# Transformer encoder layer with windowed and memory attention and gated output

A Trainium2 kernel in raw Bass, and a series of changes to it. Each change is traced through the code, then its result is given.

Each engine runs its own instruction stream, with a `Fori` over 4 blocks of 512 tokens and 64 unrolled steps per block, one weight chunk per step (on the sync engine 32 steps of two chunks). The sync engine loads weights into `raw`. The scalar engine copies each chunk to a high part in the 4-deep ring `ws`, the vector engine (GPSIMD for chunks 32 to 47) subtracts to get the low part, and the tensor engine accumulates high and low products in four `acc` banks. Attention units run in half-step slots: scores in `sc`, exponentials and normalisation in `ps`, transposes through `tp` into `pT`, and the PV product in `yb`, whose two halves are added into `y`. Semaphores order all of it, and `Count.at` turns each per-block count into a running total.

## The inputs

The reference program's inputs, by name, type and shape:

~~~text
x: float32 [1, 2048, 1024]
mem: float32 [1, 256, 1024]
norm_g: float32 [1, 1024]
mem_q_norm_g: float32 [1, 64]
w_out: float32 [1, 1280, 1024]
a_w_in: float32 [1, 1024, 2816]
a_q_norm_g: float32 [1, 64]
a_k_norm_g: float32 [1, 64]
a_sink: float32 [1, 16]
b_w_in: float32 [0, 1024, 4624]
b_f_bias: float32 [0, 16]
b_q_norm_g: float32 [0, 64]
b_k_norm_g: float32 [0, 64]
c_w_in: float32 [0, 1024, 3584]
c_pw_bias: float32 [0, 2048]
c_dw_w: float32 [0, 31, 1024]
c_dw_bias: float32 [0, 1024]
c_ln_g: float32 [0, 1024]
c_ln_b: float32 [0, 1024]
d_w_in: float32 [0, 1024, 4608]
d_q_norm_g: float32 [0, 64]
d_k_norm_g: float32 [0, 64]
d_rel_bias: float32 [0, 16, 192]
mem_norm_g: float32 [1024]
mem_w_kv: float32 [1024, 512]
mem_k_norm_g: float32 [64]
~~~

## The kernel

This version passes the check below. Parts that the changes do not touch are left out, as marked.

~~~python
from contextlib import ExitStack
import concourse.bass as bass
from concourse import mybir
F32 = mybir.dt.float32
F32R = mybir.dt.float32r
BF16 = mybir.dt.bfloat16
ALU = mybir.AluOpType
ACT = mybir.ActivationFunctionType
AX = mybir.AxisListType
P = 128
D_MODEL, SEQ, N_MEM = 1024, 2048, 256
HD = 64
CHUNK = 64
N_HEADS, KV_HEADS, MEM_HEADS = 16, 2, 4
EPS = 1e-6
BLOCK = 512
BLOCKS = SEQ // BLOCK
TILES = BLOCK // P
KT = D_MODEL // P
YT = (N_HEADS + MEM_HEADS) // 2
PAIRS = N_HEADS // 2
CPB = BLOCK // CHUNK
BIG = 3.0e38
# ... lines 24 to 26 left out
STEPS = 64
LEAD = 3
WRING = 4
YRING = 3
UNITS = STEPS // 2
A_ENDS = (7, 15, 23)
G_ENDS = {27: (0, 2), 35: (2, 4), 43: (6, 4)}
O_ENDS = {53: 0, 63: 1}
FINALS = (*A_ENDS, *G_ENDS, *O_ENDS)
PRO_CHUNKS = KT
MEM_UNITS = 8
WIN_UNITS = 16
N_UNITS = MEM_UNITS + WIN_UNITS
T_LAG, PV_LAG = 2, 3
SLOTS = {}
for i in range(MEM_UNITS + PV_LAG):
    SLOTS[2 * 13 + 2 * i] = (0, MEM_UNITS, i)
for i in range(WIN_UNITS + PV_LAG):
    SLOTS[2 * 28 + round(i * 31 / (WIN_UNITS + PV_LAG - 1))] = (MEM_UNITS, WIN_UNITS, i)
def stage(half_step, lag):
    if half_step not in SLOTS:
        return []
    first, units, i = SLOTS[half_step]
    return [first + i - lag] if 0 <= i - lag < units else []
MEM_UNIT = ((0, 0), (1, 0), (1, 1), (0, 1), (2, 0), (3, 0), (3, 1), (2, 1))
PT_SLOT = [(0, 1, 2, 1)[u % 4] if u < MEM_UNITS else u % 2 for u in range(N_UNITS)]
PV_UNITS = [u for u in range(N_UNITS) if u >= MEM_UNITS or u % 2 == 1]
MEM_PVS = MEM_UNITS // 2
TP_AT = {(23, 1): ("r", 0, 0)}
# ... lines 56 to 61 left out
TP_ORDER = sorted(TP_AT)
TP_INDEX = {key: i for i, key in enumerate(TP_ORDER)}
TP_OF = {TP_AT[key]: TP_INDEX[key] for key in TP_ORDER}
TP_HI = {}
# ... lines 66 to 68 left out
PRO_TP = 2
X_SPLIT = {46 + 2 * k: k for k in range(KT)}
X_SQUARE = {2: 0, 3: 1, 4: 2, 5: 3}
Y_GATE = {38: 0, 39: 1, **{42 + k: k for k in range(2, YT)}}
def banks(n):
    return sum(2 if e == 27 else 4 for e in FINALS if e <= n)
def bank_free(n, t):
    return {A_KV: ("o_done", t - 3), A_Q0: ("u_raw", t + 1), A_Q1: ("u_raw", 4 + t + 1), G_0: ("u_raw", 8 + t + 1),
            G_1: ("g_raw", t + 1) if t < 2 else ("u_raw", 8 + t + 1), G_2: ("g_raw", 2 + t + 1),
            O_0: ("g_raw", 6 + t + 1), O_1: ("o_done", t + 1)}[n]
POOL_LO = range(32, 48)
class Count:
    def __init__(self, sem, per, base):
        self.sem, self.per, self.base = sem, per, base
    def at(self, turn, n):
        return turn * self.per + (self.base + n)
def encoder_layer(nc, x, xT, mem, memT, w_in, w_gate0, w_out, w_kv, norm_gains, gains, sink, ident_d, alibi, out):
    ctx = ExitStack()
    with ctx:
        def sb(name, shape, dt=F32):
            return ctx.enter_context(nc.sbuf_tensor(name, shape, dt))
        def count(name, per, base):
            return Count(ctx.enter_context(nc.semaphore(name)), per, base)
# ... lines 92 to 130 left out
        den = sb("den", [P, 3, 4])
        dtot = sb("dtot", [P, 3, 4])
        rinv = sb("rinv", [P, 3, 4])
        acc = [ctx.enter_context(nc.psum_tensor(f"acc{i}", [P, 512], F32)) for i in range(TILES)]
        tp = [ctx.enter_context(nc.psum_tensor(f"tp{i}", [P, 512], F32)) for i in range(2)]
        sc = ctx.enter_context(nc.psum_tensor("sc", [P, 512], F32))
        yb = ctx.enter_context(nc.psum_tensor("yb", [P, 512], F32))
        raw_full = [count(f"raw_full{i}", 16 * UNITS // 2, 16) for i in range(2)]
        w_hi = count("w_hi", STEPS, PRO_CHUNKS)
        w_lo = count("w_lo", STEPS - len(POOL_LO), PRO_CHUNKS)
        w_lo_pool = count("w_lo_pool", len(POOL_LO), 0)
        step_done = count("step_done", STEPS - len(FINALS), PRO_CHUNKS - 2)
        acc_done = count("acc_done", 30, 4)
        nat_full = [count(f"nat_full{i}", 16, 16) for i in range(TILES)]
        xraw_full = [count(f"xraw_full{i}", 64, 0) for i in range(2)]
        xT_full = [count(f"xT_full{i}", 0, 16) for i in range(4)]
        memT_full = [count(f"memT_full{i}", 0, 16) for i in range(4)]
        mem_full = [count(f"mem_full{i}", 0, 16) for i in range(2)]
        kv_full = [count(f"kv_full{i}", 0, 16) for i in range(2)]
        x_hi = count("x_hi", KT, 2 * KT)
# ... lines 151 to 186 left out
        stored = count("stored", 128, 64)
        gx_full = count("gx_full", 0, 16)
        bias_full = count("bias_full", 0, 48)
        const = count("const", 0, 48)
        ready = count("ready", 0, 0)
        def step_over(b, n):
            if n in FINALS or n == -1:
                return acc_done, acc_done.at(b, banks(n))
            return step_done, step_done.at(b, sum(m not in FINALS for m in range(n + 1)))
        def lo_done(b, c):
            turns, c = divmod(c, STEPS)
            who = w_lo_pool if c in POOL_LO else w_lo
            return who, who.at(b, turns * who.per + sum((m in POOL_LO) == (c in POOL_LO) for m in range(c + 1)))
        block = ctx.enter_context(nc.Block())
        def w_unit(u):
            if u < 12:
                return w_in[u // 4, :, (u % 4) * 1024:(u % 4 + 1) * 1024]
            if u < 14:
                return w_gate0[:, (u - 12) * 1024:(u - 11) * 1024]
            if u < 22:
                return w_in[3 + (u - 14) // 4, :, ((u - 14) % 4) * 1024:((u - 14) % 4 + 1) * 1024]
            return w_out[(u - 22) // 5, :, ((u - 22) % 5) * 1024:((u - 22) % 5 + 1) * 1024]
        def x_tok(t):
            return y[:, 2 * t:2 * t + 2, :].rearrange("p a b -> p (a b)")
        def mem_tok(t):
            return (u_tok[:, 2:4, :], y[:, 8:10, :])[t].rearrange("p a b -> p (a b)")
        def mem_feat(k):
            return (xraw[:, k // 2, :] if k < 4 else gate[:, 6 + k // 2, :])[:, (k % 2) * 256:(k % 2 + 1) * 256]
        def kv_unit(u):
            return raw[:, u, :] if u < 2 else res[:, 2 * (u - 2):2 * (u - 1), :].rearrange("p a b -> p (a b)")
        def kv_chunk(c):
            return kv_unit(c // 2)[:, (c % 2) * 512:(c % 2 + 1) * 512]
        def kv_landed(c):
            return raw_full[c // 2] if c < 4 else kv_full[c // 2 - 2]
        y_lows = xraw[:, 0, :]
        def heads(ap):
            return ap.rearrange("p (h d) -> p h d", d=HD)
        def raw_chunk(c):
            return raw[:, (c // 2) % 2, (c % 2) * 512:(c % 2 + 1) * 512]
        @block.sync
        def _(sp):
            def load(dst, src, signal):
                sp.dma_start(dst, src).then_inc(signal.sem, 16)
            for i in range(2):
                load(xraw[:, i, :], memT[:, i * 512:(i + 1) * 512], memT_full[i])
                load(raw[:, i, :], w_kv[:, i * 1024:(i + 1) * 1024], raw_full[i])
                if i == 0:
                    load(gx[:].rearrange("p a b -> p (a b)"), norm_gains, gx_full)
                load(gate[:, 8 + i, :], memT[:, (2 + i) * 512:(3 + i) * 512], memT_full[2 + i])
            for i in range(2):
                load(mem_tok(i), mem[i * P:(i + 1) * P, :], mem_full[i])
                load(kv_unit(2 + i), w_kv[:, (2 + i) * 1024:(3 + i) * 1024], kv_full[i])
            for dst, src in ((ident[:], ident_d), (gn[:], gains), (snk[:], sink)):
                load(dst, src, const)
            for i in range(4):
                load(gate[:, 2 * i:2 * i + 2, :].rearrange("p a b -> p (a b)"),
                     xT[0, :, i * 1024:(i + 1) * 1024], xT_full[i])
                if i < 2:
                    sp.wait_ge(w_lo.sem, 2 * i + 2)
                    load(raw[:, i, :], w_unit(i), raw_full[i])
            for t in range(TILES):
                load(x_tok(t), x[t * P:(t + 1) * P, :], nat_full[t])
            for i in range(3):
                load(bias[:, i], alibi[:, i], bias_full)
            with sp.Fori(0, BLOCKS) as b:
                for u in range(UNITS):
                    split = lo_done(b, 2 * u + 1)
                    sp.wait_ge(split[0].sem, split[1])
                    sp.dma_start(raw[:, u % 2, :], w_unit((u + 2) % UNITS)).then_inc(raw_full[u % 2].sem, 16)
                    if u >= 22 and (u - 22) < KT:
                        k = u - 22
                        sp.wait_ge(x_lo.sem, x_lo.at(b, k - 1))
                        if k == 0:
                            sp.wait_ge(y_free.sem, y_free.at(b, len(PV_UNITS)))
                        sp.dma_start(xraw[:, k % 2, :], xT[bass.ds(b + 1, 1), :, k * 512:(k + 1) * 512].rearrange(
                            "a p n -> (a p) n")).then_inc(xraw_full[k % 2].sem, 16)
                    if u in (23, 30):
                        o = (23, 30).index(u)
                        sp.wait_ge(stored.sem, stored.at(b, 64 * o))
                        sp.dma_start(res[:], x[bass.ds(b * BLOCK, BLOCK), o * 512:(o + 1) * 512].rearrange(
                            "(t p) n -> p t n", p=P)).then_inc(res_full.sem, 16)
                    if u == UNITS - 1:
                        sp.wait_ge(y_lo.sem, y_lo.at(b, 2 * YT))
                        for t in range(TILES):
                            sp.dma_start(x_tok(t), x[bass.ds(b * BLOCK + (BLOCK + t * P), P), :]).then_inc(
                                nat_full[t].sem, 16)
                    if u in (28, 31):
                        o = (28, 31).index(u)
                        for t in range(TILES):
                            sp.wait_ge(o_done.sem, o_done.at(b, 4 * o + t + 1))
                            sp.dma_start(out[bass.ds(b * BLOCK + t * P, P), o * 512:(o + 1) * 512],
                                         res[:, t, :]).then_inc(stored.sem, 16)
            sp.wait_ge(stored.sem, stored.at(BLOCKS, 0))
            for i in range(2):
                sp.wait_ge(raw_full[i].sem, raw_full[i].at(BLOCKS, 16))
            for t in range(TILES):
                sp.wait_ge(nat_full[t].sem, nat_full[t].at(BLOCKS, 0))
        @block.gpsimd
        def _(pool):
            pool.memset(zeros[:], 0.0).then_inc(ready.sem, 1)
            pool.memset(half[:], -0.5).then_inc(ready.sem, 1)
            pool.memset(kTe[:, 0, 1, :], 0.0).then_inc(ready.sem, 1)
            pool.memset(ones[:], 1.0).then_inc(ready.sem, 1)
            pool.sem_inc(stored.sem, 64)
            pool.sem_inc(o_done.sem, 4)
            def power(out_, in_):
                return pool.tensor_tensor(out_, in_, half[:, 0:in_.shape[1]], ALU.pow)
            def x_power(col, val):
                pool.wait_ge(x_var.sem, val)
                power(xr[:, col:col + 1], xvar[:, col:col + 1]).then_inc(x_r.sem, 1)
            pool.wait_ge(ready.sem, 4)
            x_power(4, 1)
            x_power(5, 2)
            for t in range(2):
                pool.wait_ge(u_var.sem, t + 1)
                power(ur[:, t, 0:4], uvar[:, t, 0:4]).then_inc(u_r.sem, 1)
            with pool.Fori(0, BLOCKS) as b:
                for n in range(STEPS):
                    if n + LEAD in POOL_LO:
                        c = n + LEAD
                        pool.wait_ge(w_hi.sem, w_hi.at(b, c + 1))
                        pool.tensor_tensor(ws[:, c % WRING, 1, :], raw_chunk(c), ws[:, c % WRING, 0, :].bitcast(F32),
                                           ALU.subtract).then_inc(w_lo_pool.sem, 1)
                    for u in stage(2 * n, 1) + stage(2 * n + 1, 1):
                        pool.wait_ge(p_rinv.sem, p_rinv.at(b, u + 1))
                        segs = 2 if u < MEM_UNITS else 4
                        pv = ps[:, u % 3, :].rearrange("p (s k) -> p s k", s=segs)
                        pool.tensor_tensor(pv, pv, rinv[:, u % 3, 0:segs].unsqueeze(2).to_broadcast(
                            [P, segs, 512 // segs]), ALU.mult).then_inc(p_norm.sem, 1)
                    for s, e in enumerate(A_ENDS):
                        if n in (e + 1, e + 2):
                            for t in (2 * (n - e - 1), 2 * (n - e - 1) + 1):
                                pool.wait_ge(u_var.sem, u_var.at(b, 4 * s + t + 1))
                                power(ur[:, t, :], uvar[:, t, :]).then_inc(u_r.sem, 1)
                    if n in X_SQUARE:
                        k = X_SQUARE[n]
                        x_power(k, x_var.at(b, k + 1))
                    if n in Y_GATE:
                        k = Y_GATE[n]
                        pool.wait_ge(y_free.sem, y_free.at(b, MEM_PVS if k < 2 else len(PV_UNITS)))
                        pool.wait_ge(g_done.sem, g_done.at(b, k + 1))
                        pool.tensor_tensor(y[:, k, :], y[:, k, :], gate[:, k, :], ALU.mult).then_inc(y_prod.sem, 1)
        @block.scalar
        def _(act):
            def hi_of_chunk(c, src, landed, how_many, over):
                act.wait_ge(landed.sem, how_many)
                if over is not None:
                    act.wait_ge(over[0].sem, over[1])
                act.activation(ws[:, c % WRING, 0, :], src, ACT.Copy).then_inc(w_hi.sem, 1)
            def x_square(col, src, landed, how_many, before):
                act.wait_ge(landed.sem, how_many)
                if before is not None:
                    act.wait_ge(x_sq.sem, before)
                act.activation(tmp[:].rearrange("p a b -> p (a b)"), src, ACT.Square, scale=D_MODEL ** -0.5,
                               accum_out=xss[:, col:col + 1]).then_inc(x_sq.sem, 1)
            def x_hi_part(k, cols, src, g, wait, value):
                act.wait_ge(wait.sem, value)
                return act.activation(xnT[:, 0, k, cols], src, ACT.Copy, scale=gx[:, g, k:k + 1])
            def kv_hi(c):
                over = None if c < 4 else (acc_done, 2) if c == 7 else (step_done, c - 3)
                hi_of_chunk(c, kv_chunk(c), kv_landed(c), 16, over)
# ... lines 348 to 357 left out
            for t in range(2):
                act.wait_ge(acc_done.sem, t + 1)
                act.activation(u_tok[:, t, 0:256], acc[t][:, 0:256], ACT.Copy, scale=xr[:, 4 + t:5 + t]).then_inc(u_raw.sem, 1)
                act.wait_ge(u_raw.sem, t + 1)
                act.activation(tmp[:, t, 0:256], u_tok[:, t, 0:256], ACT.Square, scale=HD ** -0.5).then_inc(u_sq.sem, 1)
            kv_hi(6)
            kv_hi(7)
            for k in range(KT):
                if k % 2 == 0:
                    over = (acc_done, 4) if k == 6 else (step_done, 4 + k // 2)
                    act.wait_ge(over[0].sem, over[1])
                x_hi_part(k, slice(0, 512), gate[:, k, :], 0, xT_full[k // 2], 16).then_inc(x_hi.sem, 1)
                if k < LEAD:
                    hi_of_chunk(k, raw_chunk(k), raw_full[k // 2], 32, (step_done, k + 4))
                if k == 0:
                    for t in range(2):
                        act.wait_ge(acc_done.sem, 3 + t)
                        act.activation(mv[:, t, :, 0:HD], heads(acc[2 + t][:, 0:256]), ACT.Copy,
                                       scale=xr[:, 4 + t:5 + t]).then_inc(v_hi.sem, 1)
            def exponentials(b, u):
                r = u % 3
                segs = 2 if u < MEM_UNITS else 4
                w = 512 // segs
                act.wait_ge(sc_neg.sem, sc_neg.at(b, u + 1))
                for s in range(segs):
                    last = act.activation(ps[:, r, s * w:(s + 1) * w], ps[:, r, s * w:(s + 1) * w], ACT.Exp,
                                          bias=nmax[:, r, s:s + 1], scale=-1.0, accum_out=den[:, r, s:s + 1])
                if u >= MEM_UNITS:
                    act.wait_ge(sk_arg.sem, sk_arg.at(b, u - MEM_UNITS + 1))
                    last = act.activation(esk[:, r, :], dsk[:, r, :], ACT.Exp)
                last.then_inc(p_exp.sem, 1)
            def y_low(b, u):
                act.wait_ge(y_full.sem, y_full.at(b, PV_UNITS.index(u) + 1))
                if u < MEM_UNITS:
                    for hp in range(2):
                        last = act.activation(y_lows[64 * hp:64 * hp + 64, 0:256],
                                              yb[64:128, hp * 256:(hp + 1) * 256], ACT.Copy)
                else:
                    g = (u - MEM_UNITS) % 2
                    last = act.activation(y_lows[64 * g:64 * g + 64, :], yb[64:128, :], ACT.Copy)
                last.then_inc(y_half.sem, 1)
            with act.Fori(0, BLOCKS) as b:
                for n in range(STEPS):
                    c = n + LEAD
                    landed = raw_full[(c // 2) % 2]
                    hi_of_chunk(c, raw_chunk(c), landed, landed.at(b, 16 * (c // 4 + 1)), step_over(b, c - WRING))
                    if n in X_SQUARE:
                        k = X_SQUARE[n]
                        if k == 0:
                            act.wait_ge(u_ss.sem, u_ss.at(b, 0))
                        x_square(k, x_tok(k), nat_full[k], nat_full[k].at(b, 0), x_sq.at(b, k))
                    if n in X_SPLIT:
                        k = X_SPLIT[n]
                        x_hi_part(k, slice(0, 512), xraw[:, k % 2, :], 0, xraw_full[k % 2],
                                  xraw_full[k % 2].at(b, 16 * (k // 2 + 1))).then_inc(x_hi.sem, 1)
                    for half_ in range(2):
                        for u in stage(2 * n + half_ - 1, PV_LAG):
                            if u in PV_UNITS:
                                y_low(b, u)
                        key = (n, 2 * half_ + 1)
                        if key in TP_HI:
                            i = TP_AT[key][1]
                            act.wait_ge(tp_full.sem, tp_full.at(b, TP_INDEX[key] + 1))
                            act.activation(pT[:, PT_SLOT[i], 0, :], tp[TP_INDEX[key] % 2][:], ACT.Copy).then_inc(tp_hi.sem, 1)
                        for u in stage(2 * n + half_, 0):
                            exponentials(b, u)
                        if n - 1 in G_ENDS and 2 * half_ < G_ENDS[n - 1][1]:
                            k0 = G_ENDS[n - 1][0]
                            for t in (2 * half_, 2 * half_ + 1):
                                act.wait_ge(g_raw.sem, g_raw.at(b, k0 + t + 1))
                                act.activation(u_tok[:, t, :] if k0 else tmp[:, t, :], gate[:, k0 + t, :],
                                               ACT.Tanh).then_inc(g_th.sem, 1)
                        if n in A_ENDS:
                            s = A_ENDS.index(n)
                            if (s, half_) == (0, 0):
                                act.wait_ge(x_r.sem, x_r.at(b, TILES))
                            for t in (2 * half_, 2 * half_ + 1):
                                act.wait_ge(acc_done.sem, acc_done.at(b, 4 * s + t + 1))
                                act.activation(u_tok[:, t, :], acc[t][:], ACT.Copy,
                                               scale=xr[:, t:t + 1]).then_inc(u_raw.sem, 1)
                    if O_0 - 2 <= n < STEPS - 2:
                        i = n + 2 - O_0
                        over = step_over(b, n - 1)
                        act.wait_ge(y_prod.sem, y_prod.at(b, min(i, YT - 1) + 1))
                        act.wait_ge(over[0].sem, over[1])
                        act.activation(ys[:, i % YRING, 0, :], y[:, i % YT, :], ACT.Copy).then_inc(y_hi.sem, 1)
                    for s, e in enumerate(A_ENDS):
                        if n in (e + 1, e + 2):
                            for t in (2 * (n - e - 1), 2 * (n - e - 1) + 1):
                                if s == 0:
                                    act.activation(vO[:, t, :, 0:HD], heads(u_tok[:, t, P:2 * P]), ACT.Copy).then_inc(v_hi.sem, 1)
                                act.wait_ge(u_ss.sem, u_ss.at(b, 4 * s + t - 1))
                                act.activation(tmp[:, t % 2, :], u_tok[:, t, :], ACT.Square,
                                               scale=HD ** -0.5).then_inc(u_sq.sem, 1)
                    if n in A_ENDS:
                        act.wait_ge(u_raw.sem, u_raw.at(b, 4 * A_ENDS.index(n) + 4))
        @block.vector
        def _(dve):
            def lo_of_chunk(c, src, val):
                dve.wait_ge(w_hi.sem, val)
                dve.tensor_tensor(ws[:, c % WRING, 1, :], src, ws[:, c % WRING, 0, :].bitcast(F32),
                                  ALU.subtract).then_inc(w_lo.sem, 1)
            def x_mean(col, val):
                dve.wait_ge(x_sq.sem, val)
                dve.tensor_scalar(xvar[:, col:col + 1], xss[:, col:col + 1], EPS, None, ALU.add).then_inc(x_var.sem, 1)
            def x_lo_part(k, cols, src, g, val):
                dve.wait_ge(x_hi.sem, val)
                dve.scalar_tensor_tensor(out=xnT[:, 1, k, cols], in0=src, scalar=gx[:, g, k:k + 1],
                                         in1=xnT[:, 0, k, cols].bitcast(F32), op0=ALU.mult,
                                         op1=ALU.subtract).then_inc(x_lo.sem, 1)
            def head_squares(t, heads, sq_val, ss_val):
                dve.wait_ge(u_sq.sem, sq_val)
                dve.tensor_reduce(uss[:, t, 0:heads], tmp[:, t % 2, 0:heads * HD].rearrange("p (h d) -> p h d", d=HD),
                                  AX.X, ALU.add).then_inc(u_ss.sem, 1)
                dve.wait_ge(u_ss.sem, ss_val)
                dve.tensor_scalar(uvar[:, t, 0:heads], uss[:, t, 0:heads], EPS, None, ALU.add).then_inc(u_var.sem, 1)
            def scale_heads(t, h0, h1):
                v = u_tok[:, t, h0 * HD:h1 * HD].rearrange("p (h d) -> p h d", d=HD)
                return dve.tensor_tensor(v, v, ur[:, t, h0:h1].unsqueeze(2).to_broadcast([P, h1 - h0, HD]), ALU.mult)
            def kv_lo(c):
                lo_of_chunk(c, kv_chunk(c), c + 1)
# ... lines 479 to 488 left out
            dve.tensor_scalar(nsnk[:], snk[:], -1.0, None, ALU.mult).then_inc(ready.sem, 1)
            dve.tensor_scalar(gn[:, 0:2], gn[:, 0:2], HD ** -0.5, None, ALU.mult).then_inc(ready.sem, 1)
            dve.tensor_copy(vE[64:128, 0, :, :].rearrange("p a b -> p (a b)"), zeros[64:128, :]).then_inc(halo.sem, 1)
            dve.wait_ge(ready.sem, 6)
# ... lines 493 to 499 left out
            for k in range(KT):
# ... lines 501 to 503 left out
                if k == 0:
                    for t in range(2):
                        dve.wait_ge(v_hi.sem, t + 1)
                        dve.scalar_tensor_tensor(out=mv[:, t, :, HD:], in0=heads(acc[2 + t][:, 0:256]),
                                                 scalar=xr[:, 4 + t:5 + t], in1=mv[:, t, :, 0:HD].bitcast(F32), op0=ALU.mult,
                                                 op1=ALU.subtract).then_inc(v_lo.sem, 1)
                if k == 1:
                    for t in range(2):
                        dve.wait_ge(tp_full.sem, t + 1)
                        dve.tensor_scalar(mkT[:, :, t * P:(t + 1) * P],
                                          tp[t][:, 0:256].rearrange("p (k t) -> p k t", k=2), gn[:, 3:4], None,
                                          ALU.mult).then_inc(tp_free.sem, 1)
            def scores(b, u):
                r = u % 3
                if u < MEM_UNITS:
                    for s in range(2):
                        last = dve.tensor_tensor_reduce(
                            ps[:, r, s * 256:(s + 1) * 256], sc[:, s * 256:(s + 1) * 256], zeros[:], -1.0, BIG,
                            ALU.add, ALU.min, nmax[:, r, s:s + 1])
                    last.then_inc(sc_neg.sem, 1)
                    return
                c, g = (u - MEM_UNITS) // 2, (u - MEM_UNITS) % 2
                table = 2 if c == 0 else c % 2
                for s in range(4):
                    pair = 4 * g + s
                    last = dve.tensor_tensor_reduce(
                        ps[:, r, s * P:(s + 1) * P], sc[:, s * P:(s + 1) * P], bias[:, table, pair, :], -1.0,
                        nsnk[:, pair:pair + 1], ALU.add, ALU.min, nmax[:, r, s:s + 1])
                last.then_inc(sc_neg.sem, 1)
                dve.wait_ge(sc_neg.sem, sc_neg.at(b, u + 1))
                dve.tensor_tensor(dsk[:, r, :], nmax[:, r, :], nsnk[:, 4 * g:4 * g + 4],
                                  ALU.subtract).then_inc(sk_arg.sem, 1)
            def denominators(b, u):
                r = u % 3
                segs = 2 if u < MEM_UNITS else 4
                dve.wait_ge(p_exp.sem, p_exp.at(b, u + 1))
                if u >= MEM_UNITS:
                    dve.tensor_tensor(dtot[:, r, :], den[:, r, :], esk[:, r, :], ALU.add).then_inc(d_sum.sem, 1)
                    dve.wait_ge(d_sum.sem, d_sum.at(b, u - MEM_UNITS + 1))
                total = den if u < MEM_UNITS else dtot
                dve.reciprocal(rinv[:, r, 0:segs], total[:, r, 0:segs]).then_inc(p_rinv.sem, 1)
            def tp_event(b, n, place):
                key = (n, place)
                if key not in TP_INDEX:
                    return
                kind, s, t = TP_AT[key]
                bank = tp[TP_INDEX[key] % 2]
                if kind == "p":
                    dve.wait_ge(tp_hi.sem, tp_hi.at(b, TP_HI[key] + 1))
                    dve.tensor_tensor(pT[:, PT_SLOT[s], 1, :], bank[:], pT[:, PT_SLOT[s], 0, :].bitcast(F32),
                                      ALU.subtract).then_inc(tp_free.sem, 1)
                    return
                dve.wait_ge(tp_full.sem, tp_full.at(b, TP_INDEX[key] + 1))
                if kind == "r":
                    dve.tensor_scalar(rbc[:], bank[:], 0.5, None, ALU.mult).then_inc(tp_free.sem, 1)
                elif s == 0:
                    dve.tensor_scalar(kTo[:, t, :], bank[:, 0:P], gn[:, 2:3], None, ALU.mult)
                    dve.tensor_scalar(kTe[:, t, 0, :], bank[:, 0:CHUNK], gn[:, 2:3], None, ALU.mult)
                    if t == TILES - 1:
                        dve.wait_ge(halo.sem, halo.at(b, 0))
                    dve.tensor_scalar(kTe[:, t + 1, 1, :], bank[:, CHUNK:P], gn[:, 2:3], None, ALU.mult)
                    dve.tensor_scalar(mqT[:, :, t * P:(t + 1) * P], bank[:, P:3 * P].rearrange("p (k t) -> p k t", k=2),
                                      gn[:, 1:2], None, ALU.mult).then_inc(tp_free.sem, 1)
                else:
                    j0 = 4 * (s - 1)
                    for cc in range(2):
                        last = dve.tensor_scalar(qT[:, 2 * t + cc, j0:j0 + 4, :],
                                                 bank[:].rearrange("p (j c q) -> p j c q", c=2, q=CHUNK)[:, :, cc, :],
                                                 gn[:, 0:1], None, ALU.mult)
                    last.then_inc(tp_free.sem, 1)
            def y_out(b, u):
                dve.wait_ge(y_half.sem, y_half.at(b, PV_UNITS.index(u) + 1))
                if u < MEM_UNITS:
                    t, a = min(MEM_UNIT[u - 1], MEM_UNIT[u])
                    for hp in range(2):
                        h = slice(64 * hp, 64 * hp + 64)
                        last = dve.tensor_tensor(y[h, a, t * P:(t + 2) * P], yb[0:64, hp * 256:(hp + 1) * 256],
                                                 y_lows[h, 0:256], ALU.add)
                else:
                    c, g = (u - MEM_UNITS) // 2, (u - MEM_UNITS) % 2
                    h = slice(64 * g, 64 * g + 64)
                    last = dve.tensor_tensor(y[h, 2:10, c * CHUNK:(c + 1) * CHUNK],
                                             yb[0:64, :].rearrange("p (j q) -> p j q", q=CHUNK),
                                             y_lows[h, :].rearrange("p (j q) -> p j q", q=CHUNK), ALU.add)
                last.then_inc(y_free.sem, 1)
            def attention(b, n, half_):
                hs = 2 * n + half_
                for u in stage(hs, 0):
                    if u == MEM_UNITS:
                        dve.wait_ge(bias_full.sem, 48)
                    dve.wait_ge(sc_full.sem, sc_full.at(b, u + 1))
                for u in stage(hs, 1):
                    denominators(b, u)
                early = bool(stage(hs, 0) and stage(hs, 1))
                if early:
                    scores(b, stage(hs, 0)[0])
                for u in stage(hs - 1, PV_LAG):
                    if u in PV_UNITS:
                        y_out(b, u)
                if half_ == 0 and n + LEAD not in POOL_LO:
                    lo_of_chunk(n + LEAD, raw_chunk(n + LEAD), w_hi.at(b, n + LEAD + 1))
                tp_event(b, n, 2 * half_)
                for u in stage(hs, 0):
                    if not early:
                        scores(b, u)
                accumulator(b, n, 2 * half_)
                tp_event(b, n, 2 * half_ + 1)
                accumulator(b, n, 2 * half_ + 1)
            def accumulator(b, n, t):
                if n in G_ENDS and t < G_ENDS[n][1]:
                    k = G_ENDS[n][0] + t
                    dve.wait_ge(acc_done.sem, acc_done.at(b, 12 + k + 1))
                    dve.tensor_tensor(gate[:, k, :], acc[t][:], rbc[:], ALU.mult).then_inc(g_raw.sem, 1)
                if n in O_ENDS:
                    o = O_ENDS[n]
                    if t == 0:
                        dve.wait_ge(res_full.sem, res_full.at(b, 16 * (o + 1)))
                    dve.wait_ge(acc_done.sem, acc_done.at(b, 22 + 4 * o + t + 1))
                    dve.tensor_tensor(res[:, t, :], acc[t][:], res[:, t, :], ALU.add).then_inc(o_done.sem, 1)
            def silu(b, n, half_):
                if n - 2 in G_ENDS and 2 * half_ < G_ENDS[n - 2][1]:
                    k0 = G_ENDS[n - 2][0]
                    for t in (2 * half_, 2 * half_ + 1):
                        dve.wait_ge(g_th.sem, g_th.at(b, k0 + t + 1))
                        dve.scalar_tensor_tensor(out=gate[:, k0 + t, :], in0=u_tok[:, t, :] if k0 else tmp[:, t, :],
                                                 scalar=1.0, in1=gate[:, k0 + t, :], op0=ALU.add,
                                                 op1=ALU.mult).then_inc(g_done.sem, 1)
            with dve.Fori(0, BLOCKS) as b:
                for n in range(STEPS):
# ... lines 633 to 640 left out
                    for s, e in enumerate(A_ENDS):
                        if n in (e + 1, e + 2):
                            for t in (2 * (n - e - 1), 2 * (n - e - 1) + 1):
                                head_squares(t, 8, u_sq.at(b, 4 * s + t + 1), u_ss.at(b, 4 * s + t + 1))
                                if s == 0:
                                    dve.wait_ge(v_hi.sem, v_hi.at(b, t + 1))
                                    dve.tensor_tensor(vO[:, t, :, HD:], heads(u_tok[:, t, P:2 * P]),
                                                  vO[:, t, :, 0:HD].bitcast(F32), ALU.subtract).then_inc(v_lo.sem, 1)
                        if n in (e + 2, e + 3):
                            for t in (2 * (n - e - 2), 2 * (n - e - 2) + 1):
# ... lines 651 to 656 left out
                    if n == A_ENDS[0] + 6:
# ... lines 658 to 661 left out
                        dve.tensor_copy(vE[64:128, 1:].rearrange("p t a d -> p (t a d)"),
                                        vO[64:128].rearrange("p t a d -> p (t a d)").bitcast(F32)).then_inc(v_even.sem, 1)
                    if n in X_SQUARE:
                        k = X_SQUARE[n]
# ... lines 666 to 671 left out
                    if O_0 - 2 <= n < STEPS - 2:
                        i = n + 2 - O_0
                        dve.wait_ge(y_hi.sem, y_hi.at(b, i + 1))
                        dve.tensor_tensor(ys[:, i % YRING, 1, :], y[:, i % YT, :], ys[:, i % YRING, 0, :].bitcast(F32),
                                          ALU.subtract).then_inc(y_lo.sem, 1)
                    if n == 48:
                        dve.wait_ge(y_full.sem, y_full.at(b, len(PV_UNITS)))
                        dve.tensor_copy(bias[:, 2], bias[:, 0])
                        dve.tensor_copy(vE[64:128, 0], vE[64:128, TILES].bitcast(F32))
                        dve.tensor_copy(kTe[:, 0, 1, :], kTe[:, TILES, 1, :]).then_inc(halo.sem, 1)
        @block.tensor
        def _(pe):
            PASSES = ((0, 0), (0, 1), (1, 0))
            for c in range(PRO_CHUNKS):
                pe.wait_ge(w_lo.sem, c + 1)
                if c < 4:
                    pe.wait_ge(x_lo.sem, 2 * c + 2)
# ... lines 689 to 731 left out
            def p_transposes(b, u, bank):
                pe.wait_ge(p_norm.sem, p_norm.at(b, u + 1))
                for j in range(4):
                    i = (j % 2) * 2 + j // 2 if u < MEM_UNITS else j
                    last = pe.transpose(bank[:, j * P:(j + 1) * P], ps[:, u % 3, i * P:(i + 1) * P], ident[:])
                return last
            def pv(b, u):
# ... lines 739 to 759 left out
                last.then_inc(y_full.sem, 1)
            def tp_event(b, n, place):
                key = (n, place)
                if key not in TP_INDEX:
                    return
                kind, i, h = TP_AT[key]
                index = TP_INDEX[key]
                bank = tp[index % 2]
                pe.wait_ge(tp_free.sem, tp_free.at(b, max(index - 1, 0)))
                if kind == "r":
                    pe.wait_ge(r_diag.sem, r_diag.at(b, 1))
                    pe.matmul(bank[:], ones[:], tmp[:, 0, :], start=True, stop=True).then_inc(tp_full.sem, 1)
                    return
                if kind == "p":
                    p_transposes(b, i, bank).then_inc(tp_full.sem, 1)
                    return
                s, t = i, h
                pe.wait_ge(u_n.sem, u_n.at(b, 4 * s + t + 1))
                cols = (0, 2, 3) if s == 0 else (0, 1, 2, 3)
                for j, cblk in enumerate(cols):
                    last = pe.transpose(bank[:, j * P:(j + 1) * P], u_tok[:, t, cblk * P:(cblk + 1) * P], ident[:])
                last.then_inc(tp_full.sem, 1)
            def group(b, n, t):
# ... lines 783 to 786 left out
                if n < G_1:
                    m = n - G_0
                    return [(ws[:, ring, w, kk * 256 + t * P:kk * 256 + (t + 1) * P], xnT[:, a, 2 * m + kk, :])
                            for kk in range(2) for w, a in PASSES], m == 0, m == 3
                if n < O_0:
                    k = (n - G_1) % 8
                    return [(ws[:, ring, w, t * P:(t + 1) * P], xnT[:, a, k, :]) for w, a in PASSES], k == 0, k == 7
                k = (n - O_0) % YT
                yr = (n - O_0) % YRING
                return [(ys[:, yr, a, t * P:(t + 1) * P], ws[:, ring, w, :]) for a, w in PASSES], k == 0, k == YT - 1
            with pe.Fori(0, BLOCKS) as b:
                for n in range(STEPS):
                    split = lo_done(b, n)
                    pe.wait_ge(split[0].sem, split[1])
                    if n >= O_0:
                        pe.wait_ge(y_lo.sem, y_lo.at(b, n - O_0 + 1))
                    if n < KT:
                        pe.wait_ge(x_lo.sem, x_lo.at(b, n + 1 - KT))
                    tiles = 2 if G_0 <= n < G_1 else 4
                    for t in range(4):
                        if t % 2 == 0:
                            for u in stage(2 * n + t // 2, 0):
                                qk(b, u)
                        tp_event(b, n, t)
                        if t % 2 == 1:
                            for u in stage(2 * n + t // 2, PV_LAG):
# ... lines 813 to 828 left out
def head_columns():
    import numpy as np
    d = np.arange(HD)
    mem_cols = [N_HEADS * HD + h * HD + d for h in (0, 2, 1, 3)]
    win_cols = [h * HD + d for j in range(PAIRS) for h in (j, PAIRS + j)]
    return np.concatenate(mem_cols), np.concatenate(win_cols)
# ... lines 835 to 851 left out
def kernel(**inputs):
# ... lines 853 to 866 left out
    def chunks(w):
        k, n = w.shape
        return w.reshape(k // P, P, n).transpose(1, 0, 2).reshape(P, -1)
# ... lines 870 to 873 left out
    arrays = {
# ... lines 875 to 884 left out
        "gains": np.stack([np.tile(np.asarray(g), 2) for g in gains], axis=1),
# ... lines 886 to 891 left out
    for name, a in arrays.items():
        a = np.ascontiguousarray(a)
        feeds[f"in_{name}"] = a
        args.append(nc.dram_tensor(f"in_{name}", a.shape, F32, kind="ExternalInput").ap())
    args.append(nc.dram_tensor("out_0", (SEQ, D_MODEL), F32, kind="ExternalOutput").ap())
# ... lines 897 to 900 left out
~~~

## The check

Each version is built for the chip and then run in the instruction-level simulator with its race detector on. The run must end, and the outputs must be finite and agree with the reference within bounds. A version can fail by a data race (a PSUM bank conflict among them), a semaphore race, a deadlock, NaN or inf, wrong values, a read of memory that it has not written, or a refusal by the build. The simulator fills memory that was never written with NaN and refuses most reads of bytes that still belong to an earlier tile.

## Change 1, to the kernel above

~~~diff
--- before.py
+++ after.py
@@ -137,8 +137,7 @@
         yb = ctx.enter_context(nc.psum_tensor("yb", [P, 512], F32))
         raw_full = [count(f"raw_full{i}", 16 * UNITS // 2, 16) for i in range(2)]
         w_hi = count("w_hi", STEPS, PRO_CHUNKS)
-        w_lo = count("w_lo", STEPS - len(POOL_LO), PRO_CHUNKS)
-        w_lo_pool = count("w_lo_pool", len(POOL_LO), 0)
+        w_lo = count("w_lo", STEPS, PRO_CHUNKS)
         step_done = count("step_done", STEPS - len(FINALS), PRO_CHUNKS - 2)
         acc_done = count("acc_done", 30, 4)
         nat_full = [count(f"nat_full{i}", 16, 16) for i in range(TILES)]
@@ -193,10 +192,6 @@
             if n in FINALS or n == -1:
                 return acc_done, acc_done.at(b, banks(n))
             return step_done, step_done.at(b, sum(m not in FINALS for m in range(n + 1)))
-        def lo_done(b, c):
-            turns, c = divmod(c, STEPS)
-            who = w_lo_pool if c in POOL_LO else w_lo
-            return who, who.at(b, turns * who.per + sum((m in POOL_LO) == (c in POOL_LO) for m in range(c + 1)))
         block = ctx.enter_context(nc.Block())
         def w_unit(u):
             if u < 12:
@@ -250,8 +245,7 @@
                 load(bias[:, i], alibi[:, i], bias_full)
             with sp.Fori(0, BLOCKS) as b:
                 for u in range(UNITS):
-                    split = lo_done(b, 2 * u + 1)
-                    sp.wait_ge(split[0].sem, split[1])
+                    sp.wait_ge(w_lo.sem, w_lo.at(b, 2 * u + 2))
                     sp.dma_start(raw[:, u % 2, :], w_unit((u + 2) % UNITS)).then_inc(raw_full[u % 2].sem, 16)
                     if u >= 22 and (u - 22) < KT:
                         k = u - 22
@@ -302,11 +296,6 @@
                 power(ur[:, t, 0:4], uvar[:, t, 0:4]).then_inc(u_r.sem, 1)
             with pool.Fori(0, BLOCKS) as b:
                 for n in range(STEPS):
-                    if n + LEAD in POOL_LO:
-                        c = n + LEAD
-                        pool.wait_ge(w_hi.sem, w_hi.at(b, c + 1))
-                        pool.tensor_tensor(ws[:, c % WRING, 1, :], raw_chunk(c), ws[:, c % WRING, 0, :].bitcast(F32),
-                                           ALU.subtract).then_inc(w_lo_pool.sem, 1)
                     for u in stage(2 * n, 1) + stage(2 * n + 1, 1):
                         pool.wait_ge(p_rinv.sem, p_rinv.at(b, u + 1))
                         segs = 2 if u < MEM_UNITS else 4
@@ -401,6 +390,12 @@
                     c = n + LEAD
                     landed = raw_full[(c // 2) % 2]
                     hi_of_chunk(c, raw_chunk(c), landed, landed.at(b, 16 * (c // 4 + 1)), step_over(b, c - WRING))
+                    if O_0 - 2 <= n < STEPS - 2:
+                        i = n + 2 - O_0
+                        over = step_over(b, n - 1)
+                        act.wait_ge(y_prod.sem, y_prod.at(b, min(i, YT - 1) + 1))
+                        act.wait_ge(over[0].sem, over[1])
+                        act.activation(ys[:, i % YRING, 0, :], y[:, i % YT, :], ACT.Copy).then_inc(y_hi.sem, 1)
                     if n in X_SQUARE:
                         k = X_SQUARE[n]
                         if k == 0:
@@ -411,9 +406,6 @@
                         x_hi_part(k, slice(0, 512), xraw[:, k % 2, :], 0, xraw_full[k % 2],
                                   xraw_full[k % 2].at(b, 16 * (k // 2 + 1))).then_inc(x_hi.sem, 1)
                     for half_ in range(2):
-                        for u in stage(2 * n + half_ - 1, PV_LAG):
-                            if u in PV_UNITS:
-                                y_low(b, u)
                         key = (n, 2 * half_ + 1)
                         if key in TP_HI:
                             i = TP_AT[key][1]
@@ -421,6 +413,9 @@
                             act.activation(pT[:, PT_SLOT[i], 0, :], tp[TP_INDEX[key] % 2][:], ACT.Copy).then_inc(tp_hi.sem, 1)
                         for u in stage(2 * n + half_, 0):
                             exponentials(b, u)
+                        for u in stage(2 * n + half_, PV_LAG):
+                            if u in PV_UNITS:
+                                y_low(b, u)
                         if n - 1 in G_ENDS and 2 * half_ < G_ENDS[n - 1][1]:
                             k0 = G_ENDS[n - 1][0]
                             for t in (2 * half_, 2 * half_ + 1):
@@ -435,12 +430,6 @@
                                 act.wait_ge(acc_done.sem, acc_done.at(b, 4 * s + t + 1))
                                 act.activation(u_tok[:, t, :], acc[t][:], ACT.Copy,
                                                scale=xr[:, t:t + 1]).then_inc(u_raw.sem, 1)
-                    if O_0 - 2 <= n < STEPS - 2:
-                        i = n + 2 - O_0
-                        over = step_over(b, n - 1)
-                        act.wait_ge(y_prod.sem, y_prod.at(b, min(i, YT - 1) + 1))
-                        act.wait_ge(over[0].sem, over[1])
-                        act.activation(ys[:, i % YRING, 0, :], y[:, i % YT, :], ACT.Copy).then_inc(y_hi.sem, 1)
                     for s, e in enumerate(A_ENDS):
                         if n in (e + 1, e + 2):
                             for t in (2 * (n - e - 1), 2 * (n - e - 1) + 1):
@@ -597,12 +586,12 @@
                 early = bool(stage(hs, 0) and stage(hs, 1))
                 if early:
                     scores(b, stage(hs, 0)[0])
+                if half_ == 0:
+                    lo_of_chunk(n + LEAD, raw_chunk(n + LEAD), w_hi.at(b, n + LEAD + 1))
+                tp_event(b, n, 2 * half_)
                 for u in stage(hs - 1, PV_LAG):
                     if u in PV_UNITS:
                         y_out(b, u)
-                if half_ == 0 and n + LEAD not in POOL_LO:
-                    lo_of_chunk(n + LEAD, raw_chunk(n + LEAD), w_hi.at(b, n + LEAD + 1))
-                tp_event(b, n, 2 * half_)
                 for u in stage(hs, 0):
                     if not early:
                         scores(b, u)
@@ -796,8 +785,7 @@
                 return [(ys[:, yr, a, t * P:(t + 1) * P], ws[:, ring, w, :]) for a, w in PASSES], k == 0, k == YT - 1
             with pe.Fori(0, BLOCKS) as b:
                 for n in range(STEPS):
-                    split = lo_done(b, n)
-                    pe.wait_ge(split[0].sem, split[1])
+                    pe.wait_ge(w_lo.sem, w_lo.at(b, n + 1))
                     if n >= O_0:
                         pe.wait_ge(y_lo.sem, y_lo.at(b, n - O_0 + 1))
                     if n < KT:
~~~

The change gives every weight-chunk low split to the vector engine under one `w_lo` semaphore, issues the scalar engine's `ys` copy earlier and `y_low` after `exponentials`, and puts `y_out` after the first `tp_event`. Two things are to be checked: whether every `w_lo` wait equals the increments due by then, and whether no moved wait on `y_prod` or `y_full` depends on work queued behind it.

`Count.at` makes the tensor engine's wait `w_lo.at(b, n + 1)` equal 64b + 9 + n and the loader's `w_lo.at(b, 2 * u + 2)` equal 64b + 10 + 2u, the count of chunk 2u + 1. `lo_of_chunk` now runs in every step at `half_ == 0`, for chunk n + 3, so a turn adds 64, which is `STEPS`. For chunks 0 to 31 of turn 0 `lo_done` also gave 9 + c, and each later chunk adds one, in chunk order, on one engine. Waits and increments agree.

`O_0` is 44, so in scalar step n the `ys` copy has i = n - 42. Its `step_over(b, n - 1)` repeats the wait of `hi_of_chunk`, as c - 4 = n - 1. Steps 42 and 43 need products 1 and 2, from GPSIMD steps 38 and 39.

Step 44 needs product 3, gated by 20 `y_free` counts. The last unit, 23, has its PV in half step 87, so its `y_low` sits in scalar step 43, ahead of that copy. Its `y_out`, in vector step 44, follows `lo_of_chunk` of chunk 47, whose `w_hi` comes from the line before the copy. Like every unit's, its exponentials ran three slots earlier. Products 7 to 10 need Tanh from scalar step 44, ahead of the copy in step 48. No moved wait depends on work behind it.

Verdict: it passes the check.

Result: the version passed the check.

## Change 2, to the kernel above

~~~diff
--- before.py
+++ after.py
@@ -411,9 +411,6 @@
                         x_hi_part(k, slice(0, 512), xraw[:, k % 2, :], 0, xraw_full[k % 2],
                                   xraw_full[k % 2].at(b, 16 * (k // 2 + 1))).then_inc(x_hi.sem, 1)
                     for half_ in range(2):
-                        for u in stage(2 * n + half_ - 1, PV_LAG):
-                            if u in PV_UNITS:
-                                y_low(b, u)
                         key = (n, 2 * half_ + 1)
                         if key in TP_HI:
                             i = TP_AT[key][1]
@@ -421,6 +418,9 @@
                             act.activation(pT[:, PT_SLOT[i], 0, :], tp[TP_INDEX[key] % 2][:], ACT.Copy).then_inc(tp_hi.sem, 1)
                         for u in stage(2 * n + half_, 0):
                             exponentials(b, u)
+                        for u in stage(2 * n + half_, PV_LAG):
+                            if u in PV_UNITS:
+                                y_low(b, u)
                         if n - 1 in G_ENDS and 2 * half_ < G_ENDS[n - 1][1]:
                             k0 = G_ENDS[n - 1][0]
                             for t in (2 * half_, 2 * half_ + 1):
~~~

The change moves the scalar engine's `y_low` call from the half step after the PV matmuls to the same half step, behind `exponentials`. Two things are to be checked: whether `y_full` for that unit can arrive without any scalar work queued behind `y_low`, and whether `y_lows` is rewritten only after `y_out` has read the previous unit's half.

In slot i the scalar engine takes exponentials of one unit while the tensor engine runs the PV of the unit three slots older. That older unit's exponentials are therefore long queued, and the `pT` copy under `TP_HI` also stands ahead of `y_low`. Tensor step n uses chunk n, split high in scalar step n - 3. Behind `y_low` come Tanh, which `silu` uses a step later, the `u_tok` copies, which free `acc` banks for the next group, and the `ys` copy, with i = n - 42 for tensor step n + 2. The PV of step n needs none of these, so `y_full` arrives.

`y_out` reads `y_lows` with `yb[0:64]`. Take units 10 and 11, with PVs in half steps 65 and 66. `y_out` of 10 stands in vector half step 66, and `y_low` of 11 moves from scalar half step 67 to 66. Unit 14's exponentials wait on early `scores`, which precede that `y_out`, so at the old place too the ordering wait was `y_full` count 8, from the product that refills the same `yb`. The call carries that wait unchanged, and a semaphore edge does not depend on queue position. The rewrite stays behind the read.

Verdict: it passes the check.

Result: the version passed the check.

## Change 3, on top of change 1

This one passes the check and is taken as given; later changes start from it.

~~~diff
--- before.py
+++ after.py
@@ -76,7 +76,6 @@
     return {A_KV: ("o_done", t - 3), A_Q0: ("u_raw", t + 1), A_Q1: ("u_raw", 4 + t + 1), G_0: ("u_raw", 8 + t + 1),
             G_1: ("g_raw", t + 1) if t < 2 else ("u_raw", 8 + t + 1), G_2: ("g_raw", 2 + t + 1),
             O_0: ("g_raw", 6 + t + 1), O_1: ("o_done", t + 1)}[n]
-POOL_LO = range(32, 48)
 class Count:
     def __init__(self, sem, per, base):
         self.sem, self.per, self.base = sem, per, base
~~~

## Change 4, on top of change 3

~~~diff
--- before.py
+++ after.py
@@ -409,18 +409,9 @@
                         if key in TP_HI:
                             i = TP_AT[key][1]
                             act.wait_ge(tp_full.sem, tp_full.at(b, TP_INDEX[key] + 1))
-                            act.activation(pT[:, PT_SLOT[i], 0, :], tp[TP_INDEX[key] % 2][:], ACT.Copy).then_inc(tp_hi.sem, 1)
+                            act.activation(pT[:, i % 2, 0, :], tp[TP_INDEX[key] % 2][:], ACT.Copy).then_inc(tp_hi.sem, 1)
                         for u in stage(2 * n + half_, 0):
                             exponentials(b, u)
-                        for u in stage(2 * n + half_, PV_LAG):
-                            if u in PV_UNITS:
-                                y_low(b, u)
-                        if n - 1 in G_ENDS and 2 * half_ < G_ENDS[n - 1][1]:
-                            k0 = G_ENDS[n - 1][0]
-                            for t in (2 * half_, 2 * half_ + 1):
-                                act.wait_ge(g_raw.sem, g_raw.at(b, k0 + t + 1))
-                                act.activation(u_tok[:, t, :] if k0 else tmp[:, t, :], gate[:, k0 + t, :],
-                                               ACT.Tanh).then_inc(g_th.sem, 1)
                         if n in A_ENDS:
                             s = A_ENDS.index(n)
                             if (s, half_) == (0, 0):
@@ -433,12 +424,18 @@
                         if n in (e + 1, e + 2):
                             for t in (2 * (n - e - 1), 2 * (n - e - 1) + 1):
                                 if s == 0:
-                                    act.activation(vO[:, t, :, 0:HD], heads(u_tok[:, t, P:2 * P]), ACT.Copy).then_inc(v_hi.sem, 1)
+                                    act.activation(vO[:, t, 0, :], u_tok[:, t, P:2 * P], ACT.Copy).then_inc(v_hi.sem, 1)
                                 act.wait_ge(u_ss.sem, u_ss.at(b, 4 * s + t - 1))
                                 act.activation(tmp[:, t % 2, :], u_tok[:, t, :], ACT.Square,
                                                scale=HD ** -0.5).then_inc(u_sq.sem, 1)
                     if n in A_ENDS:
                         act.wait_ge(u_raw.sem, u_raw.at(b, 4 * A_ENDS.index(n) + 4))
+                    if n in G_ENDS:
+                        k0, kn = G_ENDS[n]
+                        for t in range(kn):
+                            act.wait_ge(g_raw.sem, g_raw.at(b, k0 + t + 1))
+                            act.activation(u_tok[:, t, :] if k0 else tmp[:, t, :], gate[:, k0 + t, :],
+                                           ACT.Tanh).then_inc(g_th.sem, 1)
         @block.vector
         def _(dve):
             def lo_of_chunk(c, src, val):
~~~

The change edits the scalar engine's loop: the `pT` high half is indexed by `i % 2`, the `y_low` call is dropped, Tanh moves to the end of its `G_ENDS` step, and the `vO` copy targets `vO[:, t, 0, :]`. Two things are to be checked: whether `vO` holds each head's high part where the vector engine reads it, and whether `y_half` reaches every count `y_out` awaits.

`heads` splits the 128 value columns into two heads of `HD` = 64. The vector engine takes `vO[:, t, :, 0:HD]` as the high halves and writes `vO[:, t, :, HD:]` as the low ones. The new copy targets `vO[:, t, 0, :]`, which is 128 columns under head 0 alone: head 1's values land in head 0's low half, and `vO[:, t, 1, 0:HD]` receives nothing.

The copy still increments `v_hi`. In turn 0, step 8 (e + 1 for the first of `A_ENDS`), t = 0, the vector engine's `v_hi` wait therefore passes and its subtraction reads the high halves of both heads. Head 0's were written and head 1's were not, so the read touches unwritten memory. A chip would subtract whatever those bytes hold.

`y_half` is incremented inside `y_low`, which the scalar loop no longer calls, while `y_out` of unit 1 awaits count 1 in half step 35, step 17. Unit 2's `pT` high part now goes to slot 0 where the vector engine reads `PT_SLOT` 2, but memory units begin at step 13. Both faults lie behind step 8 on the vector queue, so the `vO` read is met first.

Verdict: it reads memory that it has not written, or goes out of bounds.

Result: the version read memory that it had not written, or went out of bounds.

~~~text
RuntimeError: Attempt to read data for sbuf tensor v_odd (id: 17) accessed memory that's partially uninitialized
~~~
